# A change to a kernel

A Trainium2 kernel in Tile. Each change is traced through the code before it is run; then its result is given, and at the end why.

## The inputs

From the reference program:

~~~python
D_MODEL = 2048
BATCH = 1
SEQ = 256
DEPTH = 1
MIX_W = D_MODEL // 2
M_HEADS = 4
M_DH = MIX_W // M_HEADS
M_CONV = 4
M_CHUNK = 128
DA_HEADS = 8
DA_DH = MIX_W // (2 * DA_HEADS)
SB_HEADS = 8
SB_DH = MIX_W // SB_HEADS
Q_BLOCK = 128
N_BRANCH = 3
D_FF = ((8 * D_MODEL // 3 + 255) // 256) * 256
FF_CONV = 3
N_MOD = 6
EPS = 1e-6
IN_SIZES = (MIX_W, MIX_W, MIX_W, MIX_W, M_HEADS, M_HEADS,
            MIX_W, MIX_W, MIX_W,
            MIX_W, MIX_W, MIX_W,
            D_MODEL, D_MODEL, D_MODEL)
N_IN = sum(IN_SIZES)
kernel_name = "hybrid_mlstm_diffattn_stickbreak_convffn"
_drawn_inputs = setup_inputs
def setup_inputs(seed: int = 0) -> dict:
    key = jax.random.key(seed)
    ks = jax.random.split(key, 24)
    nrm = jax.random.normal
    L, D = DEPTH, D_MODEL
    return {
        "x": nrm(ks[0], (BATCH, SEQ, D), jnp.float32),
        "c": nrm(ks[1], (BATCH, D), jnp.float32),
        "w_ada": nrm(ks[2], (L, D, N_MOD * D), jnp.float32) * (0.5 * D ** -0.5),
        "b_ada": nrm(ks[3], (L, N_MOD * D), jnp.float32) * 0.02,
        "g_mix": 1.0 + 0.02 * nrm(ks[4], (L, D), jnp.float32),
        "g_ffn": 1.0 + 0.02 * nrm(ks[5], (L, D), jnp.float32),
        "w_in": nrm(ks[6], (L, D, N_IN), jnp.float32) * D ** -0.5,
        "b_gate_if": jnp.concatenate([0.1 * nrm(ks[7], (L, M_HEADS), jnp.float32),
                                      3.0 + 0.5 * nrm(ks[8], (L, M_HEADS), jnp.float32)], axis=-1),
        "w_mconv": nrm(ks[9], (L, M_CONV, 2 * MIX_W), jnp.float32) * M_CONV ** -0.5,
        "g_mout": 1.0 + 0.02 * nrm(ks[10], (L, M_HEADS, M_DH), jnp.float32),
        "g_dq": 1.0 + 0.02 * nrm(ks[11], (L, DA_DH), jnp.float32),
        "g_dk": 1.0 + 0.02 * nrm(ks[12], (L, DA_DH), jnp.float32),
        "lam_q1": 0.1 * nrm(ks[13], (L, DA_DH), jnp.float32),
        "lam_k1": 0.1 * nrm(ks[14], (L, DA_DH), jnp.float32),
        "lam_q2": 0.1 * nrm(ks[15], (L, DA_DH), jnp.float32),
        "lam_k2": 0.1 * nrm(ks[16], (L, DA_DH), jnp.float32),
        "g_dsub": 1.0 + 0.02 * nrm(ks[17], (L, 2 * DA_DH), jnp.float32),
        "w_branch": nrm(ks[18], (L, N_BRANCH, MIX_W, D), jnp.float32) * MIX_W ** -0.5,
        "w_out": nrm(ks[19], (L, D, D), jnp.float32) * D ** -0.5,
        "w_up": nrm(ks[20], (L, D, 2 * D_FF), jnp.float32) * D ** -0.5,
        "w_ffconv": nrm(ks[21], (L, FF_CONV, D_FF), jnp.float32) * FF_CONV ** -0.5,
        "w_down": nrm(ks[22], (L, D_FF, D), jnp.float32) * D_FF ** -0.5,
    }
def setup_inputs(seed=0):
    import zlib
    import numpy as np
    out = dict(_drawn_inputs(seed))
    spreads = {}
    factors = {'g_mix': 8.0,
     'g_ffn': 8.0,
     'g_mout': 8.0,
     'g_dq': 8.0,
     'g_dk': 8.0,
     'lam_q1': 8.0,
     'lam_k1': 8.0,
     'lam_q2': 8.0,
     'lam_k2': 8.0,
     'g_dsub': 8.0}
    for name, (base, spread) in spreads.items():
        noise = np.random.default_rng([zlib.crc32(name.encode()), seed]).standard_normal(out[name].shape)
        drawn = base * np.exp(spread * noise) if base else spread * noise
        out[name] = __import__('jax').numpy.asarray(drawn.astype(out[name].dtype))
    for name, factor in factors.items():
        out[name] = (out[name] * factor).astype(out[name].dtype)
    return out
~~~

## The kernel

This version passes the check below. Parts that the changes do not touch are left out, as marked.

~~~python
# ... lines 1 to 6 stand in the diff
from concourse.masks import make_identity
from concourse._compat import with_exitstack
F32 = mybir.dt.float32
F32R = mybir.dt.float32r
AF = mybir.ActivationFunctionType
ALU = mybir.AluOpType
AX = mybir.AxisListType
PSUM = bass.MemoryType.PSUM
P = 128
S = 256
NT = S // P
D = 2048
KD = D // P
MW = 1024
KM = MW // P
DFF = 5632
MH = 4
MDH = 256
HEADS = 8
EPS = 1e-6
LAM_INIT = 0.8 - 0.6 * math.exp(-0.3 * 0)
BIG = 3.0e38
C_MQ, C_MK, C_MV, C_MO = 0, 1024, 2048, 3072
C_IF = 4096
C_SQ, C_SK, C_SV = 7176, 8200, 9224
C_GM, C_GD, C_GS = 10248, 12296, 14344
# ... lines 33 to 39 left out
):
    nc = tc.nc
    x2d, out2d = x[0], out[0]
    w_ada, w_in, w_out, w_up, w_down = w_ada[0], w_in[0], w_out[0], w_up[0], w_down[0]
# ... lines 44 to 62 stand in the diff
    ident = const.tile([P, P], F32, name="ident")
# ... lines 64 to 69 stand in the diff
        nc.gpsimd.affine_select(out=m, in_=m, compare_op=cmp, fill=fill, base=0,
                                pattern=[[step, P]], channel_multiplier=chan)
        return m
    tri = masked("tri", 1.0, 0.0, 1, -1, ALU.is_gt)
    mstrict = masked("mstrict", 1.0, 0.0, -1, 1, ALU.is_gt)
    mcausal = masked("mcausal", 1.0, 0.0, -1, 1, ALU.is_ge)
    mdiff = masked("mdiff", BIG, -BIG, 1, -1, ALU.is_ge)
# ... lines 77 to 139 stand in the diff
            try:
                next(queue[0])
                done += 1
            except StopIteration:
                queue.popleft()
    def drain(queue):
        pump(queue, 1 << 30)
# ... lines 147 to 231 stand in the diff
    def split(hi, lo, src):
        A.copy(hi, src)
        V.tensor_tensor(lo, src, hi.bitcast(F32), ALU.subtract)
    hh = slots.tile([P, KD, S], F32R, tag="hh", name="hh")
    hl = slots.tile([P, KD, S], F32R, tag="hl", name="hl")
    hact = (lambda kt: hh[:, kt, :], lambda kt: hl[:, kt, :])
# ... lines 238 to 241 left out
        for tt in range(NT):
# ... lines 243 to 246 left out
    def norm_x(xt):
        ss = const.tile([P, NT], F32, name="ss1")
        sqd = slot(0, "sqd")
        for tt in range(NT):
            A.activation(sqd, xt[tt], AF.Square, accum_out=ss[:, tt:tt + 1])
        A.activation(ss, ss, AF.Sqrt, scale=1.0 / D, bias=eps_c)
        V.reciprocal(ss, ss)
        for tt in range(NT):
            A.activation(xt[tt], xt[tt], AF.Copy, scale=ss[:, tt:tt + 1])
        for k2 in range(KD // 2):
            pb = bank("pxt")
            for j in range(2):
                for tt in range(NT):
# ... lines 260 to 285 stand in the diff
        return lambda b: [(slice(0, 512), t[:, b * MW + ch * 512:b * MW + (ch + 1) * 512])]
    def dest_D(i):
        def f(b):
            pieces = []
            for lo_, hi_, t in ((0, 8, None), (8, 1032, dq), (1032, 2056, dk), (2056, 3080, dv)):
# ... lines 291 to 293 left out
                if t is None:
                    d = zif[:, b, s_:e_]
                else:
                    d = t[:, b * MW + s_ - lo_:b * MW + e_ - lo_]
# ... lines 298 to 305 stand in the diff
    for ch in range(2):
        first.append(("F", C_SK + ch * 512, 512, dest_F(skT, ch), 1.0))
    for ch in range(2):
# ... lines 309 to 359 stand in the diff
                A.activation(e4[:, j, :], e4[:, j, :], AF.Exp, scale=-1.0)
# ... lines 361 to 370 stand in the diff
                    V.tensor_tensor(sp[:, c0:c0 + P], sp[:, c0:c0 + P], mstrict, ALU.mult)
                yield
                pu = bank("pu")
                T.matmul(pu[:, 0:384], lhsT=tri, rhs=sp, start=True, stop=False)
# ... lines 375 to 379 left out
                yield
                po = bank("po")
                T.matmul(po[:, 0:S], lhsT=sv[:, h * P:(h + 1) * P], rhs=z[:, 0:S], start=True, stop=False)
                T.matmul(po[:, P:S], lhsT=sv[:, MW + h * P:MW + (h + 1) * P], rhs=z[:, 256:384], start=False, stop=True)
# ... lines 384 to 390 stand in the diff
            V.tensor_reduce(rs[:, i], sq.rearrange("p (t g d) -> p t g d", t=NT, d=64), AX.X, ALU.add)
            yield
        A.activation(rs, rs, AF.Sqrt, scale=1.0 / 64, bias=eps_c)
        V.reciprocal(rs, rs)
        yield
        qT, kT = slot(0, "qdT"), slot(1, "kdT")
        for i, (t, dst, g) in enumerate(((dq, qT, gdq_c), (dk, kT, gdk_c))):
# ... lines 398 to 403 left out
            for h2 in range(4):
                pb = bank("pdt")
                for j in range(2):
                    for tt in range(NT):
                        h = 2 * h2 + j
                        T.transpose(pb[:, j * S + tt * P:j * S + (tt + 1) * P],
# ... lines 410 to 416 stand in the diff
            sc, nm = [], tmp.tile([P, 2, 2], F32, tag="nm", name="nm")
            sm = tmp.tile([P, 2, 2], F32, tag="sm", name="sm")
            pcs = [bank("psc0"), bank("psc1")]
            for cc in range(2):
                cp = slice(cc * 64, cc * 64 + 64)
                T.matmul(pcs[cc][:, 0:P], lhsT=qT[cp, hs:hs + P], rhs=kT[cp, hs:hs + P], start=True, stop=True)
# ... lines 423 to 429 stand in the diff
                A.copy(t[:, P:S], pcs[cc][:, P:S])
                V.tensor_reduce(nm[:, cc, 0:1], t[:, 0:P], AX.X, ALU.max, negate=True)
                V.tensor_reduce(nm[:, cc, 1:2], t[:, P:384], AX.X, ALU.max, negate=True)
                sc.append(t)
# ... lines 434 to 441 left out
            for tt, cs in enumerate((slice(0, P), slice(P, 384))):
                V.tensor_scalar(a_[:, cs], a_[:, cs], sm[:, 0, tt:tt + 1], None, ALU.mult)
                V.scalar_tensor_tensor(a_[:, cs], sc[1][:, cs], sm[:, 1, tt:tt + 1], a_[:, cs], ALU.mult, ALU.add)
            yield
# ... lines 446 to 460 stand in the diff
        diff.out = (lambda kt: oh[:, kt, :], lambda kt: ol[:, kt, :])
        sq2 = slot(0, "dsq2")
        ro = const.tile([P, NT * HEADS], F32, name="ro")
        A.activation(sq2, od, AF.Square)
        V.tensor_reduce(ro, sq2.rearrange("p (g d) -> p g d", d=P), AX.X, ALU.add)
        yield
        A.activation(ro, ro, AF.Sqrt, scale=1.0 / P, bias=eps_c)
# ... lines 468 to 474 left out
    def to_features(tok, oh, ol, gcol):
        for h2 in range(KM // 2):
# ... lines 477 to 482 left out
            for j in range(2):
                h = 2 * h2 + j
                g = gcol(h)
                src = pb[:, j * S:(j + 1) * S]
# ... lines 487 to 489 left out
    def mlstm(mqT, mkT, sig):
# ... lines 491 to 505 left out
        A.activation(le, le, AF.Exp, scale=-1.0)
        A.activation(le, le, AF.Ln, bias=1.0)
# ... lines 508 to 523 left out
        a_c = const.tile([P, NT, MH], F32, name="a_c")
# ... lines 525 to 528 left out
        num = slot(0, "num")
        numv = num.rearrange("p (t h d) -> p t h d", t=NT, h=MH)
        den = const.tile([P, NT, MH], F32, name="den")
        ssq = const.tile([P, NT, MH], F32, name="ssq")
# ... lines 533 to 539 stand in the diff
            for c0 in (0, 256):
                V.tensor_tensor(ex[:, c0:c0 + P], ex[:, c0:c0 + P], mcausal, ALU.mult)
            yield
            psc = bank("psc")
# ... lines 544 to 568 left out
        A.activation(ssq, ssq, AF.Sqrt, scale=1.0 / MDH, bias=eps_c)
# ... lines 570 to 573 left out
        for tt in range(NT):
            for h in range(MH):
                V.scalar_tensor_tensor(numv[:, tt, h, :], numv[:, tt, h, :], ssq[:, tt, h:h + 1],
                                       sigv[:, tt, h, :], ALU.mult, ALU.mult)
            yield
        oh = slots.tile([P, KM, S], F32R, tag="s1", name="omh")
        ol = slots.tile([P, KM, S], F32R, tag="s2", name="oml")
# ... lines 581 to 639 stand in the diff
                for sft in (1, 2, 3):
                    V.scalar_tensor_tensor(yf[:, sft:S], src[:, 0:S - sft], wc(3 - sft), yf[:, sft:S],
                                           ALU.mult, ALU.add)
            for b in range(2):
                sg = wide("sg")
                yb = y[:, b * 512:(b + 1) * 512]
                A.activation(sg, yb, AF.Sigmoid)
                V.tensor_tensor(yb, yb, sg, ALU.mult)
# ... lines 648 to 677 stand in the diff
                k = 4 * ch + 2 * k2 + j
# ... lines 679 to 718 stand in the diff
                for sft in (1, 2):
                    V.scalar_tensor_tensor(yf[:, sft:S], src[:, 0:S - sft], wc(2 - sft), yf[:, sft:S],
                                           ALU.mult, ALU.add)
            for b in range(2):
                sg = wide("sg")
                A.activation(sg, y[b], AF.Sigmoid)
                V.tensor_tensor(y[b], y[b], sg, ALU.mult)
            tick()
# ... lines 727 to 733 stand in the diff
        drain(ada)
        act = (lambda kt: ath[kt // 8][:, kt % 8, :], lambda kt: atl[kt // 8][:, kt % 8, :])
        for n in range(4):
            acc = gemm("T", act, w_down, c0 * 512, n * 512, 512, 0, 4 * (c1 - c0))
# ... lines 738 to 744 stand in the diff
            tick()
_INS = ['x', 'c', 'w_ada', 'b_ada', 'g_mix', 'g_ffn', 'w_in', 'b_gate_if', 'w_mconv', 'g_mout', 'g_dq', 'g_dk',
        'lam_q1', 'lam_k1', 'lam_q2', 'lam_k2', 'g_dsub', 'w_branch', 'w_out', 'w_up', 'w_ffconv', 'w_down']
_OUTS = [((1, 256, 2048), 'float32')]
def kernel(**inputs):
# ... lines 750 to 756 left out
    for name in _INS:
        a = _np.ascontiguousarray(inputs[name])
        arrays[f"in_{name}_dram"] = a
        args.append(nc.dram_tensor(f"in_{name}_dram", a.shape, _mybir.dt.from_np(a.dtype), kind="ExternalInput").ap())
# ... lines 761 to 767 stand in the diff
    return got[0]
~~~

## The check

Each version is built for the chip and then run in the instruction-level simulator with its race detector on. The run must end, and the outputs must be finite and agree with the reference within bounds. A version can fail by a data race, a semaphore race, a deadlock, NaN or inf, wrong values, a read of memory that it has not written, or a refusal by the build. The simulator fills memory that was never written with NaN and refuses most reads of bytes that still belong to an earlier tile. Tile gives a tile its slot at its first write; tiles of one tag take their slots in the order in which the code first writes them, while other ready work may be reordered; a deadlock over slots is found when the kernel is built. The race detector takes semaphore waits and drains, with what follows from them, as order. Queue order serves between TensorE's matmuls and transposes, except in the row-tile case below; on another engine it does not order a compute instruction's write after an earlier compute instruction's read, whatever the distance. It also counts as data races, when nothing orders them, two engines on one PSUM bank and 32-partition quadrant, reads included; two matmuls from different row tiles of one tiling mode into one bank and quadrant; and two Pool instructions in which different Q7 cores both read or both write the same 16 partitions, the cores being counted from each operand's start partition. A wait on an engine's compute instruction covers its earlier compute instructions. Most reads of SBUF or PSUM bytes last written under another tensor's name are refused, padding included.

## Change 1, to the kernel above

~~~diff
--- before.py
+++ after.py
@@ -1,6 +1,6 @@
 import math
 from collections import deque
-from contextlib import ExitStack
+from contextlib import ExitStack, nullcontext
 import concourse.bass as bass
 import concourse.tile as tile
 from concourse import mybir
@@ -44,19 +44,23 @@
     w_branch = w_branch[0]
     const = ctx.enter_context(tc.tile_pool(name="const", bufs=1))
     slots = ctx.enter_context(tc.tile_pool(name="slots", bufs=1))
-    rawp = ctx.enter_context(tc.tile_pool(name="rawp", bufs=4))
-    hip = ctx.enter_context(tc.tile_pool(name="hip", bufs=2))
-    lop = ctx.enter_context(tc.tile_pool(name="lop", bufs=2))
-    accp = ctx.enter_context(tc.tile_pool(name="accp", bufs=2))
+    rawp = ctx.enter_context(tc.tile_pool(name="rawp", bufs=3))
+    adap = ctx.enter_context(tc.tile_pool(name="adap", bufs=3))
+    hip = ctx.enter_context(tc.tile_pool(name="hip", bufs=4))
+    lop = ctx.enter_context(tc.tile_pool(name="lop", bufs=4))
     tmp = ctx.enter_context(tc.tile_pool(name="tmp", bufs=2))
-    gp = ctx.enter_context(tc.tile_pool(name="gp", bufs=2, space=PSUM))
+    gp = ctx.enter_context(tc.tile_pool(name="gp", bufs=3, space=PSUM))
     mx = ctx.enter_context(tc.tile_pool(name="mx", bufs=4, space=PSUM))
-    def slot(i, name, n=2048):
+    adaps = ctx.enter_context(tc.tile_pool(name="adaps", bufs=1, space=PSUM))
+    def slot(i, name):
+        n = NT * MH * (MDH + 1) if i == 2 else 2048
         return slots.tile([P, n], F32, tag=f"s{i}", name=name)
     def bank(name):
         return mx.tile([P, 512], F32, tag="mx", name=name)
     def wide(name):
-        return tmp.tile([P, 512], F32, tag="wide", name=name, bufs=5)
+        return tmp.tile([P, 512], F32, tag="wide", name=name, bufs=3)
+    def sidewide(name):
+        return tmp.tile([P, 512], F32, tag="sidewide", name=name, bufs=4)
     def small(name):
         return tmp.tile([P, 256], F32, tag="small", name=name, bufs=3)
     V, A, T = nc.vector, nc.scalar, nc.tensor
@@ -64,6 +68,8 @@
     make_identity(nc, ident)
     ones = const.tile([P, P], F32, name="ones")
     nc.gpsimd.memset(ones, 1.0)
+    ones_r = const.tile([P, P], F32R, name="ones_r")
+    A.copy(ones_r, ones)
     def masked(name, base, fill, chan, step, cmp):
         m = const.tile([P, P], F32, name=name)
         nc.gpsimd.memset(m, base)
@@ -77,63 +83,70 @@
     eps_c = const.tile([P, 1], F32, name="eps_c")
     nc.gpsimd.memset(eps_c, EPS)
     rows = slot(2, "rows")
-    crow = rows[0:KD, 0:P]
+    crow, csig, rowsA = rows[0:KD, 0:P], rows[0:KD, P:2 * P], rows[0:80, 2 * P:3 * P]
     nc.sync.dma_start(crow, c[0].rearrange("(k p) -> k p", p=P))
-    rowsA = rows[0:43, 256:384]
+    A.activation(csig, crow, AF.Sigmoid)
+    b_rows = b_ada[0].rearrange("(k p) -> k p", p=P)
     nc.scalar.dma_start(rowsA[0:16], g_mix[0].rearrange("(k p) -> k p", p=P))
-    nc.scalar.dma_start(rowsA[16:32], g_ffn[0].rearrange("(k p) -> k p", p=P))
-    nc.scalar.dma_start(rowsA[32:40], g_mout[0].rearrange("h (k p) -> (h k) p", p=P))
-    nc.scalar.dma_start(rowsA[40:41], g_dsub)
-    for r in range(2):
-        nc.scalar.dma_start(rowsA[41:42, r * 64:(r + 1) * 64], g_dq)
-        nc.scalar.dma_start(rowsA[42:43, r * 64:(r + 1) * 64], g_dk)
-    rowsB = rows[0:64, 384:512]
-    nc.scalar.dma_start(rowsB, w_mconv[0].rearrange("j (k p) -> (j k) p", p=P))
-    NF = DFF // P
-    rowsC = rows[0:NF, 512:896].rearrange("k (j p) -> k j p", j=3)
-    nc.scalar.dma_start(rowsC, w_ffconv[0].rearrange("j (k p) -> k j p", p=P))
-    bif = const.tile([MH, 2], F32, name="bif")
-    nc.scalar.dma_start(bif, b_gate_if.rearrange("o (g h) -> h (o g)", h=MH))
-    lamv = rows[0:1, 896:1152].rearrange("o (v d) -> o v d", v=4)
-    for i, lv in enumerate((lam_q1, lam_k1, lam_q2, lam_k2)):
-        nc.scalar.dma_start(lamv[:, i, :], lv)
-    csig = rows[0:KD, P:2 * P]
-    A.activation(csig, crow, AF.Sigmoid)
+    nc.scalar.dma_start(rowsA[16:48], b_rows[0:32])
+    nc.scalar.dma_start(rowsA[48:80], b_rows[48:80])
     V.tensor_tensor(csig, csig, crow, ALU.mult)
     pc = bank("pc")
     T.transpose(pc[:, 0:KD], csig, ident[:KD, :KD])
-    ccol = const.tile([P, KD], F32, name="ccol")
-    V.tensor_copy(ccol, pc[:, 0:KD])
-    pv = bank("pv")
-    T.transpose(pv[:, 0:43], rowsA, ident[:43, :43])
-    T.transpose(pv[:, 43:107], rowsB, ident[:64, :64])
-    for j in range(3):
-        T.transpose(pv[:, 107 + 44 * j:151 + 44 * j], rowsC[:, j, :], ident[:NF, :NF])
-    cols = const.tile([P, 239], F32, name="cols")
-    A.copy(cols, pv[:, 0:239])
-    gmix_c, gffn_c = cols[:, 0:16], cols[:, 16:32]
-    gmout_c = cols[:, 32:40]
-    mconv_c = cols[:, 43:107]
-    ffconv_c = cols[:, 107:239]
-    gsub_c = const.tile([P, 1], F32, name="gsub_c")
-    V.tensor_scalar(gsub_c, cols[:, 40:41], 1.0 - LAM_INIT, None, ALU.mult)
-    gdq_c = const.tile([P, 1], F32, name="gdq_c")
-    V.tensor_scalar(gdq_c, cols[:, 41:42], 64.0 ** -0.5, None, ALU.mult)
-    gdk_c = cols[:, 42:43]
-    lp = rows[0:1, 1152:1280].rearrange("o (v d) -> o v d", v=2)
-    V.tensor_tensor(lp, lamv[:, 0::2, :], lamv[:, 1::2, :], ALU.mult)
-    ls = const.tile([1, 2], F32, name="ls")
-    V.tensor_reduce(ls, lp, AX.X, ALU.add)
-    A.activation(ls, ls, AF.Exp)
-    nl = const.tile([1, 1], F32, name="nl")
-    V.scalar_tensor_tensor(nl, ls[:, 1:2], -LAM_INIT, ls[:, 0:1], ALU.add, ALU.subtract)
-    plam = bank("plam")
-    T.matmul(plam[:, 0:1], lhsT=ones[0:1, :], rhs=nl, start=True, stop=True)
+    T.transpose(pc[:, KD:KD + 80], rowsA, ident[:80, :80])
+    colsA = const.tile([P, KD + 80], F32, name="colsA")
+    V.tensor_copy(colsA[:, 0:KD], pc[:, 0:KD])
+    V.tensor_copy(colsA[:, KD:KD + 80], pc[:, KD:KD + 80])
+    ccol, gmix_c = colsA[:, 0:16], colsA[:, 16:32]
+    bsh1_c, bsc1_c, bsh2_c, bsc2_c = (colsA[:, 32 + 16 * i:48 + 16 * i] for i in range(4))
+    for b_c in (bsc1_c, bsc2_c):
+        V.tensor_scalar(b_c, b_c, 1.0, None, ALU.add)
+    NF = DFF // P
+    cols = const.tile([P, 223], F32, name="cols")
+    gffn_c, gmout_c = cols[:, 0:16], cols[:, 16:24]
+    gsub_c, gdq_c, gdk_c = cols[:, 24:25], cols[:, 25:26], cols[:, 26:27]
+    mconv_c = cols[:, 27:91]
+    ffconv_c = cols[:, 91:223]
+    bif = const.tile([MH, 2], F32, name="bif")
     nlam = const.tile([P, 1], F32, name="nlam")
-    V.tensor_copy(nlam, plam[:, 0:1])
+    def late_vectors():
+        rows = slot(3, "rows2")
+        rowsB, rowsC = rows[0:27, 0:P], rows[0:64, P:2 * P]
+        rowsD = rows[0:NF, 2 * P:5 * P].rearrange("k (j p) -> k j p", j=3)
+        ld = nc.sync.dma_start
+        ld(rowsB[0:16], g_ffn[0].rearrange("(k p) -> k p", p=P))
+        ld(rowsB[16:24], g_mout[0].rearrange("h (k p) -> (h k) p", p=P))
+        ld(rowsB[24:25], g_dsub)
+        for r in range(2):
+            ld(rowsB[25:26, r * 64:(r + 1) * 64], g_dq)
+            ld(rowsB[26:27, r * 64:(r + 1) * 64], g_dk)
+        ld(rowsC, w_mconv[0].rearrange("j (k p) -> (j k) p", p=P))
+        ld(rowsD, w_ffconv[0].rearrange("j (k p) -> k j p", p=P))
+        ld(bif, b_gate_if.rearrange("o (g h) -> h (o g)", h=MH))
+        lamv = rows[0:1, 640:896].rearrange("o (v d) -> o v d", v=4)
+        for i, lv in enumerate((lam_q1, lam_k1, lam_q2, lam_k2)):
+            ld(lamv[:, i, :], lv)
+        pv = bank("pv")
+        T.transpose(pv[:, 0:27], rowsB, ident[:27, :27])
+        T.transpose(pv[:, 27:91], rowsC, ident[:64, :64])
+        for j in range(3):
+            T.transpose(pv[:, 91 + NF * j:91 + NF * (j + 1)], rowsD[:, j, :], ident[:NF, :NF])
+        A.copy(cols, pv[:, 0:223])
+        V.tensor_scalar(gsub_c, gsub_c, 1.0 - LAM_INIT, None, ALU.mult)
+        V.tensor_scalar(gdq_c, gdq_c, 64.0 ** -0.5, None, ALU.mult)
+        lp = rows[0:1, 896:1024].rearrange("o (v d) -> o v d", v=2)
+        V.tensor_tensor(lp, lamv[:, 0::2, :], lamv[:, 1::2, :], ALU.mult)
+        ls = const.tile([1, 2], F32, name="ls")
+        V.tensor_reduce(ls, lp, AX.X, ALU.add)
+        A.activation(ls, ls, AF.Exp)
+        nl = const.tile([1, 1], F32, name="nl")
+        V.scalar_tensor_tensor(nl, ls[:, 1:2], -LAM_INIT, ls[:, 0:1], ALU.add, ALU.subtract)
+        plam = bank("plam")
+        T.matmul(plam[:, 0:1], lhsT=ones[0:1, :], rhs=nl, start=True, stop=True)
+        V.tensor_copy(nlam, plam[:, 0:1])
     side = deque()
     ada = deque()
-    state = {"credit": 0.0, "side": 0.0}
+    state = {"ada": 0.0, "side": 0.0, "split": None, "load": None, "hold": None}
     def pump(queue, n):
         done = 0
         while queue and done < n:
@@ -147,85 +160,130 @@
     rates = {"ada": 0.0, "side": 1.0}
     def tick():
         for key, queue in (("ada", ada), ("side", side)):
-            state[key] = state.get(key, 0.0) + rates[key]
+            state[key] += rates[key]
             n = int(state[key])
             state[key] -= n
             pump(queue, n)
-    def ada_acc(col0):
-        acc = accp.tile([P, 512], F32, tag="acc", name=f"acc{col0}")
-        nc.gpsimd.memset(acc, 0.0)
-        nc.scalar.dma_start(acc[0:1, :], b_ada[0:1, col0:col0 + 512])
+    def ada_mac(accs, raw, kt0, nk):
+        for k in range(nk):
+            kt = kt0 + k
+            acc = accs[kt % len(accs)]
+            if kt < len(accs):
+                V.tensor_scalar(acc, raw[:, k, :], ccol[:, kt:kt + 1], None, ALU.mult)
+            else:
+                V.scalar_tensor_tensor(acc, raw[:, k, :], ccol[:, kt:kt + 1], acc, ALU.mult, ALU.add)
+    def partition_sums(acc):
+        pm = adaps.tile([P, 512], F32, tag="adaps", name="pm")
+        for k in range(4):
+            T.transpose(pm[:, k * P:(k + 1) * P], acc[:, k * P:(k + 1) * P], ident)
+        sums = tmp.tile([P, 4], F32, tag="sums", name="sums")
+        V.tensor_reduce(sums, pm.rearrange("p (k f) -> p k f", k=4), AX.X, ALU.add)
+        return sums
+    def ada_first(k0):
+        accs = [adap.tile([P, 512], F32, tag="acc", name="acc", bufs=2)]
+        if k0 == 0:
+            accs.append(sidewide("acc2"))
         for q in range(4):
             raw = rawp.tile([P, 4, 512], F32, tag="raw", name="raw")
-            nc.sync.dma_start(raw, w_ada[q * 512:(q + 1) * 512, col0:col0 + 512]
-                              .rearrange("(k p) f -> p k f", p=P))
-            for k in range(4):
-                kt = 4 * q + k
-                V.scalar_tensor_tensor(acc, raw[:, k, :], ccol[:, kt:kt + 1], acc, ALU.mult, ALU.add)
+            for i in range(2):
+                c0 = i * D + k0 * P
+                nc.sync.dma_start(raw[:, :, i * 256:(i + 1) * 256], w_ada[q * 512:(q + 1) * 512, c0:c0 + 256]
+                                  .rearrange("(k p) f -> p k f", p=P))
+            ada_mac(accs, raw, 4 * q, 4)
+            yield
+        if k0 == 0:
+            V.tensor_tensor(accs[0], accs[0], accs[1], ALU.add)
+        pm = partition_sums(accs[0])
+        ks = slice(k0, k0 + 2)
+        V.tensor_tensor(b1[:, ks], pm[:, 0:2], bsh1_c[:, ks], ALU.add)
+        V.tensor_tensor(a1[:, ks], pm[:, 2:4], bsc1_c[:, ks], ALU.add)
+        V.tensor_tensor(a1[:, ks], a1[:, ks], gmix_c[:, ks], ALU.mult)
+        make_h(k0, k0 + 2)
+    def ada_late(comp, g):
+        acc = adap.tile([P, 512], F32, tag="acc", name="acc", bufs=2)
+        c0 = comp * D + g * 512
+        for q in range(8):
+            raw = adap.tile([P, 2, 512], F32, tag="ada", name="araw")
+            with tc.issue_after(state["load"].ins):
+                nc.sync.dma_start(raw, w_ada[q * 256:(q + 1) * 256, c0:c0 + 512].rearrange("(k p) f -> p k f", p=P))
+            with tc.issue_after(state["split"].ins):
+                ada_mac([acc], raw, 2 * q, 2)
             yield acc
-    def ada_columns(comp, g):
-        for acc in ada_acc(comp * D + g * 512):
-            yield None
-        pm = bank("pm")
-        for k in range(4):
-            T.matmul(pm[:, k:k + 1], lhsT=acc[:, k * P:(k + 1) * P], rhs=ones[:, 0:1], start=True, stop=True)
-        yield pm
-    def ada_scale_shift(sh, sc, g, gcol, a_c, b_c):
-        for pm in ada_columns(sc, g):
-            yield
-        V.scalar_tensor_tensor(a_c[:, 4 * g:4 * g + 4], pm[:, 0:4], 1.0, gcol[:, 4 * g:4 * g + 4], ALU.add, ALU.mult)
-        for pm in ada_columns(sh, g):
-            yield
-        V.tensor_copy(b_c[:, 4 * g:4 * g + 4], pm[:, 0:4])
+    def ada_columns(comp, bcol, dst, gcol=None):
+        for g in range(4):
+            for acc in ada_late(comp, g):
+                yield
+            pm = partition_sums(acc)
+            ks = slice(4 * g, 4 * g + 4)
+            V.tensor_tensor(dst[:, ks], pm[:, 0:4], bcol[:, ks], ALU.add)
+            if gcol is not None:
+                V.tensor_tensor(dst[:, ks], dst[:, ks], gcol[:, ks], ALU.mult)
     def ada_row(comp, dst):
         for g in range(4):
-            for acc in ada_acc(comp * D + g * 512):
+            for acc in ada_late(comp, g):
                 yield
-            pr = bank("pr")
-            T.matmul(pr, lhsT=ones, rhs=acc, start=True, stop=True)
+            br = adap.tile([P, 2, 512], F32, tag="ada", name="br")[:, 0, :]
+            c0 = comp * D + g * 512
+            nc.gpsimd.dma_start(br[0:1, :], b_ada[0:1, c0:c0 + 512])
+            V.tensor_tensor(acc[0:1, :], acc[0:1, :], br[0:1, :], ALU.add)
+            pr = adaps.tile([P, 512], F32, tag="adaps", name="pr")
+            parts = adap.tile([P, 2, 512], F32R, tag="ada", name="parts")
+            split(parts[:, 0, :], parts[:, 1, :], acc)
+            for i in range(2):
+                T.matmul(pr, lhsT=ones_r, rhs=parts[:, i, :], start=i == 0, stop=i == 1)
             A.copy(dst[:, g * 512:(g + 1) * 512], pr)
     a1 = const.tile([P, KD], F32, name="a1")
     b1 = const.tile([P, KD], F32, name="b1")
     a2 = const.tile([P, KD], F32, name="a2")
     b2 = const.tile([P, KD], F32, name="b2")
-    def weights(rows, n):
-        raw = rawp.tile([P, 4, 512], F32, tag="raw", name="raw")
-        nc.sync.dma_start(raw[:, :, :n], rows.rearrange("(k p) f -> p k f", p=P))
-        hi = hip.tile([P, 4, 512], F32R, tag="hi", name="hi")
-        lo = lop.tile([P, 4, 512], F32R, tag="lo", name="lo")
-        A.copy(hi[:, :, :n], raw[:, :, :n])
-        V.tensor_tensor(lo[:, :, :n], raw[:, :, :n], hi[:, :, :n].bitcast(F32), ALU.subtract)
-        return hi, lo
-    def gemm(orient, act, W, row0, col0, n, kt0, kt1, last_evac=None, mov0=0):
-        acc = gp.tile([P, 2, 512], F32, tag="gp", name="gp")
+    def weights(rows, nk, n, hold=None):
+        if nk == 2:
+            raw = adap.tile([P, 2, 512], F32, tag="ada", name="raw2")
+        else:
+            raw = rawp.tile([P, 4, 512], F32, tag="raw", name="raw")
+        state["load"] = nc.sync.dma_start(raw[:, :nk, :n], rows.rearrange("(k p) f -> p k f", p=P))
+        his, los = [], []
+        for k0 in range(0, nk, 2):
+            hi = hip.tile([P, 2, 512], F32R, tag="hi", name="hi")
+            lo = lop.tile([P, 2, 512], F32R, tag="lo", name="lo")
+            A.copy(hi[:, :, :n], raw[:, k0:k0 + 2, :n])
+            with tc.issue_after(hold.ins) if hold else nullcontext():
+                state["split"] = V.tensor_tensor(lo[:, :, :n], raw[:, k0:k0 + 2, :n], hi[:, :, :n].bitcast(F32),
+                                                 ALU.subtract)
+            his.append(hi)
+            los.append(lo)
+        return his, los
+    def gemm(orient, act, W, row0, col0, n, kt0, kt1, hold=None):
+        acc = [gp.tile([P, 512], F32, tag="gp", name="gp") for _ in range(2)]
         ah, al = act
+        started, left = set(), {}
+        nt = 2 if orient == "T" else n // P
+        per = 1 if orient == "T" else 2
+        def mms(t, ks, s0, wh, wl):
+            if orient == "T":
+                o, sl = acc[t][:, :n], slice(t * P, (t + 1) * P)
+            else:
+                o, sl = acc[t // 2][:, (t % 2) * S:(t % 2 + 1) * S], slice(t * P, (t + 1) * P)
+            for w, acts in ((wh, (ah, al)), (wl, (ah,))):
+                for k in ks:
+                    wk = w[k // 2][:, k % 2, :]
+                    for a in acts:
+                        b = t // per
+                        start = b not in started
+                        started.add(b)
+                        kw = dict(start=start, stop=s0 + k == kt1 - 1 and w is wl, skip_group_check=True)
+                        if orient == "T":
+                            T.matmul(o, lhsT=a(s0 + k)[:, sl], rhs=wk[:, :n], **kw)
+                        else:
+                            T.matmul(o, lhsT=wk[:, sl], rhs=a(s0 + k), **kw)
         for s0 in range(kt0, kt1, 4):
+            nk = min(4, kt1 - s0)
             r0 = row0 + s0 * P
-            wh, wl = weights(W[r0:r0 + 512, col0:col0 + n], n)
-            first, last = s0 == kt0, s0 + 4 >= kt1
-            if orient == "T":
-                for tt in range(NT):
-                    o = acc[:, tt, :n]
-                    ts = slice(tt * P, (tt + 1) * P)
-                    for k in range(4):
-                        kt = s0 + k
-                        T.matmul(o, lhsT=ah(kt)[:, ts], rhs=wh[:, k, :n], start=first and k == 0, stop=False)
-                        T.matmul(o, lhsT=al(kt)[:, ts], rhs=wh[:, k, :n], start=False, stop=False)
-                    for k in range(4):
-                        T.matmul(o, lhsT=ah(s0 + k)[:, ts], rhs=wl[:, k, :n], start=False,
-                                 stop=last and k == 3)
-            else:
-                for f in range(n // P):
-                    o = acc[:, f // 2, (f % 2) * S:(f % 2 + 1) * S]
-                    fs = slice(f * P, (f + 1) * P)
-                    for k in range(4):
-                        kt = s0 + k
-                        T.matmul(o, lhsT=wh[:, k, fs], rhs=ah(kt), start=first and k == 0 and f % 2 == 0,
-                                 stop=False, skip_group_check=True)
-                        T.matmul(o, lhsT=wh[:, k, fs], rhs=al(kt), start=False, stop=False, skip_group_check=True)
-                    for k in range(4):
-                        T.matmul(o, lhsT=wl[:, k, fs], rhs=ah(s0 + k), start=False,
-                                 stop=last and k == 3, skip_group_check=True)
+            wh, wl = weights(W[r0:r0 + nk * P, col0:col0 + n], nk, n, hold if s0 > kt0 else None)
+            last = s0 + nk >= kt1
+            for ks in ([range(nk)] if last else [range(k0, k0 + 2) for k0 in range(0, nk, 2)]):
+                for t in range(nt):
+                    mms(t, ks, s0, wh, wl)
             if not last:
                 tick()
         return acc
@@ -260,26 +318,20 @@
                     k = 2 * k2 + j
                     T.transpose(pb[:, j * S + tt * P:j * S + (tt + 1) * P], xt[tt][:, k * P:(k + 1) * P], ident)
             A.copy(xnT[k2 // 4][:, (k2 % 4) * 512:(k2 % 4 + 1) * 512], pb)
-    def make_h(g):
-        for k in range(4):
-            kt = 4 * g + k
+    def make_h(kt0, kt1):
+        for kt in range(kt0, kt1):
             t = small("ht")
             V.tensor_scalar(t, xnT_k(kt), a1[:, kt:kt + 1], b1[:, kt:kt + 1], ALU.mult, ALU.add)
             split(hh[:, kt, :], hl[:, kt, :], t)
-    ada_groups = [ada_scale_shift(0, 1, g, gmix_c, a1, b1) for g in range(4)]
-    next(ada_groups[0])
     xt = load_x()
-    for _ in range(3):
-        next(ada_groups[0])
+    h0 = ada_first(0)
+    next(h0)
     norm_x(xt)
-    for _ in ada_groups[0]:
+    for _ in h0:
         pass
-    make_h(0)
-    sqT, skT, sv = slot(0, "sqT"), slot(1, "skT"), slot(2, "sv")
+    sqT, skT, sv = slot(0, "sqT"), slot(1, "skT"), slot(2, "sv")[:, 0:2048]
     dq, dk, dv = slot(5, "dq"), slot(6, "dk"), slot(7, "dv")
     zif = const.tile([P, NT, 8], F32, name="zif")
-    mv = slots.tile([P, NT, MH, MDH + 1], F32, tag="s10", name="mv")
-    nc.gpsimd.memset(mv[:, :, :, MDH:MDH + 1], 1.0)
     def dest_F(t, ch):
         return lambda b: [(slice(0, 512), t[:, ch * 1024 + b * 512:ch * 1024 + (b + 1) * 512])]
     def dest_T(t, ch):
@@ -298,8 +350,7 @@
                 pieces.append((slice(s_ - i * 440, e_ - i * 440), d))
             return pieces
         return f
-    def dest_V(ch):
-        return lambda b: [(slice(0, 512), mv[:, b, 2 * ch:2 * ch + 2, 0:MDH])]
+    NE = 12
     first = []
     for ch in range(2):
         first.append(("F", C_SQ + ch * 512, 512, dest_F(sqT, ch), 128.0 ** -0.5))
@@ -309,51 +360,54 @@
         first.append(("T", C_SV + ch * 512, 512, dest_T(sv, ch), 1.0))
     for i in range(7):
         first.append(("T", C_IF + 440 * i, 440, dest_D(i), 1.0))
-    for ch in range(2):
-        first.append(("T", C_MV + ch * 512, 512, dest_V(ch), 1.0))
     def shaped(src, dst):
         return src.rearrange("p (a b) -> p a b", a=dst.shape[1]) if len(dst.shape) == 3 else src
-    def partial(ci, kt0, kt1):
+    def partial(ci, kt0, kt1, on_pool=True):
         orient, col0, n, dest, scale = first[ci]
         acc = gemm(orient, hact, w_in, 0, col0, n, kt0, kt1)
         for b in range(2):
+            if kt0 and on_pool:
+                t = wide("part")
+                A.activation(t[:, :n], acc[b][:, :n], AF.Copy, scale=scale)
             for cs, d in dest(b):
-                src = shaped(acc[:, b, cs], d)
                 if kt0 == 0:
-                    A.activation(d, src, AF.Copy, scale=scale)
+                    A.activation(d, shaped(acc[b][:, cs], d), AF.Copy, scale=scale)
+                elif on_pool:
+                    nc.gpsimd.tensor_tensor(d, d, shaped(t[:, cs], d), ALU.add)
                 else:
-                    V.scalar_tensor_tensor(d, src, scale, d, ALU.mult, ALU.add)
+                    V.scalar_tensor_tensor(d, shaped(acc[b][:, cs], d), scale, d, ALU.mult, ALU.add)
         tick()
+    ada.extend(ada_first(k0) for k0 in range(2, KD, 2))
+    rates["ada"] = 0.4
+    for ci in range(10):
+        partial(ci, 0, 2)
+    for ci in range(10):
+        partial(ci, 2, 4)
+    with tc.issue_after(state["load"].ins):
+        late_vectors()
     rates["ada"] = 0.8
-    ada.append(ada_groups[1])
-    for ci in range(10):
+    for ci in range(10, 13):
         partial(ci, 0, 4)
+    for ci in range(13):
+        partial(ci, 4, 8)
+    for ci in range(NE):
+        partial(ci, 8, 12)
     drain(ada)
-    make_h(1)
-    ada.extend([ada_groups[2], ada_groups[3]])
-    for ci in range(10):
-        partial(ci, 4, 8)
-    for ci in range(10, 15):
-        partial(ci, 0, 8)
-    drain(ada)
-    make_h(2)
-    make_h(3)
-    rates["ada"] = 0.0
     def stick():
         oh = slots.tile([P, KM, S], F32R, tag="s3", name="osh")
         ol = slots.tile([P, KM, S], F32R, tag="s4", name="osl")
         stick.out = (lambda kt: oh[:, kt, :], lambda kt: ol[:, kt, :])
-        e8, z8 = slot(8, "e8"), slot(9, "z8")
-        for b0 in range(0, HEADS, 4):
+        ez = slot(9, "ez")
+        for b0 in range(0, HEADS, 2):
             zs = []
-            e4 = e8[:, 0:1536].rearrange("p (j t) -> p j t", j=4)
-            for j in range(4):
+            e4 = ez[:, 0:768].rearrange("p (j t) -> p j t", j=2)
+            for j in range(2):
                 h = b0 + j
                 pz = bank("pz")
                 hs = h * S
                 T.matmul(pz[:, 0:256], lhsT=skT[:, hs:hs + P], rhs=sqT[:, hs:hs + S], start=True, stop=True)
                 T.matmul(pz[:, 256:384], lhsT=skT[:, hs + P:hs + S], rhs=sqT[:, hs + P:hs + S], start=True, stop=True)
-                z = z8[:, j * 384:(j + 1) * 384]
+                z = ez[:, 768 + j * 384:768 + (j + 1) * 384]
                 V.tensor_copy(z, pz[:, 0:384])
                 zs.append(z)
                 A.activation(e4[:, j, :], z, AF.Abs)
@@ -361,10 +415,10 @@
                 yield
             A.activation(e4, e4, AF.Ln, bias=1.0)
             yield
-            for j in range(4):
+            for j in range(2):
                 h = b0 + j
                 z = zs[j]
-                sp = wide("sp")[:, 0:384]
+                sp = sidewide("sp")[:, 0:384]
                 V.scalar_tensor_tensor(sp, z, 0.0, e4[:, j, :], ALU.max, ALU.add)
                 V.scalar_tensor_tensor(z, z, 0.0, e4[:, j, :], ALU.min, ALU.subtract)
                 for c0 in (0, 256):
@@ -384,7 +438,7 @@
                 split(oh[:, h, :], ol[:, h, :], po[:, 0:S])
                 yield
     def diff():
-        sq = slot(2, "dsq")
+        sq = slot(2, "dsq")[:, 0:2048]
         rs = const.tile([P, 2, NT, 16], F32, name="rs")
         for i, t in enumerate((dq, dk)):
             A.activation(sq, t, AF.Square)
@@ -410,7 +464,7 @@
                                     t[:, tt * MW + h * P:tt * MW + (h + 1) * P], ident)
                 A.activation(dst[:, h2 * 512:(h2 + 1) * 512], pb, AF.Copy, scale=g)
                 yield
-        od = slot(2, "od")
+        od = slot(2, "od")[:, 0:2048]
         odv = od.rearrange("p (t h d) -> p t h d", t=NT, h=HEADS)
         for h in range(HEADS):
             hs = h * S
@@ -423,7 +477,7 @@
                 T.matmul(pcs[cc][:, P:384], lhsT=qT[cp, hs + P:hs + S], rhs=kT[cp, hs:hs + S], start=True, stop=True)
             md = mdiff.unsqueeze(1).broadcast_to([P, 2, P])
             for cc in range(2):
-                t = wide("dsc")[:, 0:384]
+                t = sidewide("dsc")[:, 0:384]
                 tv3 = t.rearrange("p (b s) -> p b s", s=P)
                 pv3 = pcs[cc][:, 0:384].rearrange("p (b s) -> p b s", s=P)
                 V.tensor_tensor(tv3[:, 0::2, :], pv3[:, 0::2, :], md, ALU.min)
@@ -446,15 +500,14 @@
             pa = bank("pa")
             for b in range(3):
                 T.transpose(pa[:, b * P:(b + 1) * P], a_[:, b * P:(b + 1) * P], ident)
-            aT = wide("aT")[:, 0:384]
+            aT = sidewide("aT")[:, 0:384]
             A.copy(aT, pa[:, 0:384])
             yield
-            po = bank("pod")
             v_ = lambda st: dv[:, st * MW + h * P:st * MW + (h + 1) * P]
-            T.matmul(po[:, 0:P], lhsT=aT[:, 0:P], rhs=v_(0), start=True, stop=True)
-            T.matmul(po[:, P:S], lhsT=aT[:, P:256], rhs=v_(0), start=True, stop=False)
-            T.matmul(po[:, P:S], lhsT=aT[:, 256:384], rhs=v_(1), start=False, stop=True)
-            A.copy(odv[:, :, h, :], po[:, 0:S].rearrange("p (t d) -> p t d", t=NT))
+            T.matmul(pa[:, 0:P], lhsT=aT[:, 0:P], rhs=v_(0), start=True, stop=True)
+            T.matmul(pa[:, P:S], lhsT=aT[:, P:256], rhs=v_(0), start=True, stop=False)
+            T.matmul(pa[:, P:S], lhsT=aT[:, 256:384], rhs=v_(1), start=False, stop=True)
+            A.copy(odv[:, :, h, :], pa[:, 0:S].rearrange("p (t d) -> p t d", t=NT))
             yield
         oh = slots.tile([P, KM, S], F32R, tag="s6", name="odh")
         ol = slots.tile([P, KM, S], F32R, tag="s7", name="odl")
@@ -533,7 +586,7 @@
         for h in range(MH):
             pm_ = bank("pmb")
             T.matmul(pm_[:, 0:S], lhsT=sel[:, h, :], rhs=M, start=True, stop=True)
-            ex = wide("ex")[:, 0:384]
+            ex = sidewide("ex")[:, 0:384]
             V.tensor_scalar(ex[:, 0:S], pm_[:, 0:S], a_c[:, 0, h:h + 1], 0.0, ALU.subtract, ALU.max)
             V.tensor_scalar(ex[:, S:384], pm_[:, P:S], a_c[:, 1, h:h + 1], 0.0, ALU.subtract, ALU.max)
             A.activation(ex, ex, AF.Exp, scale=-1.0)
@@ -581,59 +634,76 @@
         mlstm.out = (lambda kt: oh[:, kt, :], lambda kt: ol[:, kt, :])
         yield from to_features(num, oh, ol, lambda h: gmout_c[:, h:h + 1])
     mg = []
+    def mg_of(ch, b):
+        return mg[ch // 2][:, (ch % 2) * 1024 + b * 512:(ch % 2) * 1024 + (b + 1) * 512]
+    def gates(col_g, ch, dst):
+        acc = gemm("F", hact, w_in, 0, col_g + ch * 512, 512, 0, KD)
+        for b in range(2):
+            A.activation(dst(ch, b), acc[b], AF.Sigmoid)
+        tick()
     def branch(bi, col_g, act, order):
         for ch in range(4):
-            acc = gemm("F", hact, w_in, 0, col_g + ch * 512, 512, 0, KD)
-            sg = [wide("sg"), wide("sg")]
-            for b in range(2):
-                A.activation(sg[b], acc[:, b, :], AF.Sigmoid)
-            tick()
+            if order == 0:
+                sg = [mg_of(ch, 0), mg_of(ch, 1)]
+            else:
+                sg = [wide("sg"), wide("sg")]
+                gates(col_g, ch, lambda c_, b: sg[b])
             accb = gemm("F", act, w_branch[bi], 0, ch * 512, 512, 0, KM)
             for b in range(2):
-                d = mg[ch // 2][:, (ch % 2) * 1024 + b * 512:(ch % 2) * 1024 + (b + 1) * 512]
-                sgb = sg[b]
-                if order == 0:
-                    V.tensor_tensor(d, accb[:, b, :], sgb, ALU.mult)
-                else:
-                    V.tensor_tensor(sgb, accb[:, b, :], sgb, ALU.mult)
-                    V.tensor_tensor(d, d, sgb, ALU.add)
+                d = mg_of(ch, b)
+                V.tensor_tensor(sg[b], accb[b], sg[b], ALU.mult)
+                if order:
+                    V.tensor_tensor(d, d, sg[b], ALU.add)
                 if order == 2:
                     h0 = (ch % 2) * 4 + 2 * b
                     split(mgh[ch // 2][:, h0:h0 + 2, :], mgl[ch // 2][:, h0:h0 + 2, :],
                           d.rearrange("p (a t) -> p a t", a=2))
             tick()
-    rates["ada"] = 0.36
-    gt1 = [None]
-    gt2 = [None]
+    rates["ada"] = 0.0
     def ada_rest():
-        for g in range(4):
-            yield from ada_scale_shift(3, 4, g, gffn_c, a2, b2)
-        gt1[0] = slot(10, "gt1", NT * MH * (MDH + 1))
-        yield from ada_row(2, gt1[0])
-    for ci in range(15):
-        partial(ci, 8, 16)
+        yield from ada_columns(3, bsh2_c, b2)
+        yield from ada_columns(4, bsc2_c, a2, gffn_c)
+    ada.append(ada_rest())
+    rates["side"] = 2.4
+    for ci in range(13):
+        partial(ci, 12 if ci < NE else 8, 16, on_pool=False)
         if ci == 5:
             side.append(stick())
+    rates["side"] = 2.0
+    rates["ada"] = 0.9
+    mg.append(slot(8, "mg0"))
+    for ch in range(2):
+        gates(C_GS, ch, mg_of)
     drain(side)
-    mg += [slot(8, "mg0"), slot(9, "mg1")]
-    rates["side"] = 3.0
-    ada.append(ada_rest())
+    mg.append(slot(9, "mg1"))
     side.append(diff())
+    rates["side"] = 3.4
+    for ch in range(2, 4):
+        gates(C_GS, ch, mg_of)
     branch(2, C_GS, stick.out, 0)
     drain(side)
     sig = slot(5, "sig")
+    rates["ada"] = 1.2
     for ch in range(2):
         acc = gemm("T", hact, w_in, 0, C_MO + ch * 512, 512, 0, KD)
         for tt in range(NT):
-            A.activation(sig[:, tt * MW + ch * 512:tt * MW + (ch + 1) * 512], acc[:, tt, :], AF.Sigmoid)
+            A.activation(sig[:, tt * MW + ch * 512:tt * MW + (ch + 1) * 512], acc[tt], AF.Sigmoid)
+        tick()
+    mv = slots.tile([P, NT, MH, MDH + 1], F32, tag="s2", name="mv")
+    nc.gpsimd.memset(mv[:, :, :, MDH:MDH + 1], 1.0)
+    for ch in range(2):
+        acc = gemm("T", hact, w_in, 0, C_MV + ch * 512, 512, 0, KD)
+        for tt in range(NT):
+            A.copy(mv[:, tt, 2 * ch:2 * ch + 2, 0:MDH], acc[tt].rearrange("p (h d) -> p h d", h=2))
         tick()
     mqT, mkT = slot(3, "mqT"), slot(4, "mkT")
+    rates["ada"] = 0.2
     for t, col0, f0 in ((mqT, C_MQ, 0), (mkT, C_MK, 8)):
         for ch in range(2):
             acc = gemm("F", hact, w_in, 0, col0 + ch * 512, 512, 0, KD)
             y = t[:, ch * 1024:(ch + 1) * 1024]
             for f in range(4):
-                src = acc[:, f // 2, (f % 2) * S:(f % 2 + 1) * S]
+                src = acc[f // 2][:, (f % 2) * S:(f % 2 + 1) * S]
                 yf = y[:, f * S:(f + 1) * S]
                 wc = lambda j: mconv_c[:, j * 16 + f0 + ch * 4 + f:j * 16 + f0 + ch * 4 + f + 1]
                 A.activation(yf, src, AF.Copy, scale=wc(3))
@@ -648,30 +718,47 @@
             tick()
     side.append(mlstm(mqT, mkT, sig))
     rates["side"] = 2.0
+    rates["ada"] = 0.9
     branch(1, C_GD, diff.out, 1)
     drain(side)
     mgh = [slots.tile([P, 8, S], F32R, tag=f"s{i}", name=f"mgh{i}") for i in (3, 4)]
     mgl = [slots.tile([P, 8, S], F32R, tag=f"s{i}", name=f"mgl{i}") for i in (5, 6)]
-    x2 = [slot(0, "x2a"), slot(7, "x2b")]
-    for tt in range(NT):
-        nc.scalar.dma_start(x2[tt], x2d[tt * P:(tt + 1) * P, :])
+    gt1 = slot(0, "gt1")
+    ada.append(ada_row(2, gt1))
+    rates["ada"] = 1.4
     branch(0, C_GM, mlstm.out, 2)
     drain(ada)
+    x2 = [slot(1, "x2a")[:, 0:D], slot(2, "x2b")[:, 0:D]]
+    for tt in range(NT):
+        nc.gpsimd.dma_start(x2[tt], x2d[tt * P:(tt + 1) * P, :])
     mact = (lambda kt: mgh[kt // 8][:, kt % 8, :], lambda kt: mgl[kt // 8][:, kt % 8, :])
     xT = [slot(8, "xTa"), slot(9, "xTb")]
     ss2 = const.tile([P, NT, 4], F32, name="ss2")
+    r2 = const.tile([P, NT], F32, name="r2")
     for ch in range(4):
         acc = gemm("T", mact, w_out, 0, ch * 512, 512, 0, KD)
         cs = slice(ch * 512, (ch + 1) * 512)
         for tt in range(NT):
             t = wide("t512")
-            V.tensor_tensor(t, acc[:, tt, :], gt1[0][:, cs], ALU.mult)
+            V.tensor_tensor(t, acc[tt], gt1[:, cs], ALU.mult)
             V.tensor_tensor(x2[tt][:, cs], x2[tt][:, cs], t, ALU.add)
             A.activation(t, x2[tt][:, cs], AF.Square, accum_out=ss2[:, tt, ch:ch + 1])
+            if ch == 2 and tt == 1:
+                A.activation(r2[:, 0:1], ss2[:, 1, 2:3], AF.Sqrt)
+            if ch == 3:
+                r = r2[:, tt:tt + 1]
+                V.tensor_reduce(r, ss2[:, tt, :], AX.X, ALU.add)
+                A.activation(r, r, AF.Sqrt, scale=1.0 / D, bias=eps_c)
+                V.reciprocal(r, r)
+                dg = small("dg")[:, 0:P]
+                state["hold"] = V.tensor_scalar(dg, ident, r, None, ALU.mult)
+                if tt == 0:
+                    prb = bank("prb")
+                T.matmul(prb[:, tt * P:(tt + 1) * P], lhsT=ones, rhs=dg, start=True, stop=True)
         for k2 in range(2):
             pb = bank("px2")
-            for j in range(2):
-                for tt in range(NT):
+            for tt in range(NT):
+                for j in range(2):
                     k = 4 * ch + 2 * k2 + j
                     T.transpose(pb[:, j * S + tt * P:j * S + (tt + 1) * P], x2[tt][:, k * P:(k + 1) * P], ident)
             for j in range(2):
@@ -679,40 +766,33 @@
                 A.activation(xT[k // 8][:, (k % 8) * S:(k % 8 + 1) * S], pb[:, j * S:(j + 1) * S], AF.Copy,
                              scale=a2[:, k:k + 1])
         tick()
-    r2 = const.tile([P, NT], F32, name="r2")
-    V.tensor_reduce(r2, ss2, AX.X, ALU.add)
-    A.activation(r2, r2, AF.Sqrt, scale=1.0 / D, bias=eps_c)
-    V.reciprocal(r2, r2)
-    prb = bank("prb")
-    for tt in range(NT):
-        dg = small("dg")[:, 0:P]
-        V.tensor_scalar(dg, ident, r2[:, tt:tt + 1], None, ALU.mult)
-        T.matmul(prb[:, tt * P:(tt + 1) * P], lhsT=ones, rhs=dg, start=True, stop=True)
-    rbc = small("rbc")
-    A.copy(rbc, prb[:, 0:S])
     hh2 = slots.tile([P, KD, S], F32R, tag="hh", name="hh2")
     hl2 = slots.tile([P, KD, S], F32R, tag="hl", name="hl2")
     h2act = (lambda kt: hh2[:, kt, :], lambda kt: hl2[:, kt, :])
-    for k4 in range(4):
-        u = xT[k4 // 2][:, (k4 % 2) * 1024:(k4 % 2 + 1) * 1024].rearrange("p (k t) -> p k t", k=4)
-        V.tensor_tensor(u, u, rbc.unsqueeze(1).broadcast_to([P, 4, S]), ALU.mult)
-        for j in range(4):
-            k = 4 * k4 + j
-            A.activation(hh2[:, k, :], u[:, j, :], AF.Identity, bias=b2[:, k:k + 1])
-            V.scalar_tensor_tensor(hl2[:, k, :], u[:, j, :], b2[:, k:k + 1], hh2[:, k, :].bitcast(F32),
-                                   ALU.add, ALU.subtract)
-    gt2[0] = slot(8, "gt2")
-    ada.append(ada_row(5, gt2[0]))
-    rates["ada"] = 0.4
+    lows = []
+    for k in range(0, KD, 2):
+        u = xT[k // 8][:, (k % 8) * S:(k % 8 + 2) * S].rearrange("p (k t) -> p k t", k=2)
+        with tc.issue_after(lows[-3].ins if len(lows) > 2 else state["hold"].ins):
+            V.tensor_tensor(u, u, prb[:, 0:S].unsqueeze(1).broadcast_to([P, 2, S]), ALU.mult)
+        for j in range(2):
+            b = b2[:, k + j:k + j + 1]
+            A.activation(hh2[:, k + j, :], u[:, j, :], AF.Identity, bias=b)
+            lows.append(V.scalar_tensor_tensor(hl2[:, k + j, :], u[:, j, :], b, hh2[:, k + j, :].bitcast(F32),
+                                               ALU.add, ALU.subtract))
+    state["hold"] = lows[5]
+    gt2 = slot(8, "gt2")
+    rates["ada"] = 0.8
     NCH = DFF // 512
     for half, (c0, c1) in enumerate(((0, 6), (6, NCH))):
-        ath = [slots.tile([P, 8, S], F32R, tag=f"s{i}", name=f"ath{i}") for i in (1, 2, 3)]
-        atl = [slots.tile([P, 8, S], F32R, tag=f"s{i}", name=f"atl{i}") for i in (4, 5, 6)]
+        ath = [slots.tile([P, 8, S], F32R, tag=f"s{i}", name=f"ath{i}") for i in (0, 3, 4)]
+        atl = [slots.tile([P, 8, S], F32R, tag=f"s{i}", name=f"atl{i}") for i in (5, 6, 7)]
         for ch in range(c0, c1):
-            accg = gemm("F", h2act, w_up, 0, ch * 512, 512, 0, KD)
+            if ch == 1:
+                ada.append(ada_row(5, gt2))
+            accg = gemm("F", h2act, w_up, 0, ch * 512, 512, 0, KD, hold=state["hold"] if ch == 0 else None)
             y = [wide("y"), wide("y")]
             for f in range(4):
-                src = accg[:, f // 2, (f % 2) * S:(f % 2 + 1) * S]
+                src = accg[f // 2][:, (f % 2) * S:(f % 2 + 1) * S]
                 yf = y[f // 2][:, (f % 2) * S:(f % 2 + 1) * S]
                 wc = lambda j: ffconv_c[:, j * 44 + ch * 4 + f:j * 44 + ch * 4 + f + 1]
                 A.activation(yf, src, AF.Copy, scale=wc(2))
@@ -727,7 +807,7 @@
             accu = gemm("F", h2act, w_up, 0, DFF + ch * 512, 512, 0, KD)
             i, j0 = (ch - c0) // 2, ((ch - c0) % 2) * 4
             for b in range(2):
-                V.tensor_tensor(y[b], accu[:, b, :], y[b], ALU.mult)
+                V.tensor_tensor(y[b], accu[b], y[b], ALU.mult)
                 ks = slice(j0 + 2 * b, j0 + 2 * b + 2)
                 split(ath[i][:, ks, :], atl[i][:, ks, :], y[b].rearrange("p (a t) -> p a t", a=2))
             tick()
@@ -738,7 +818,7 @@
             cs = slice(n * 512, (n + 1) * 512)
             for tt in range(NT):
                 t = wide("t512")
-                V.tensor_tensor(t, acc[:, tt, :], gt2[0][:, cs], ALU.mult)
+                V.tensor_tensor(t, acc[tt], gt2[:, cs], ALU.mult)
                 V.tensor_tensor(x2[tt][:, cs], x2[tt][:, cs], t, ALU.add)
                 if half == 1:
                     nc.scalar.dma_start(out2d[tt * P:(tt + 1) * P, cs], x2[tt][:, cs])
@@ -761,7 +841,7 @@
     for i, (shape, dtype) in enumerate(_OUTS):
         dt = _mybir.dt.from_np(_np.dtype(dtype))
         args.append(nc.dram_tensor(f"out_{i}_dram", shape, dt, kind="ExternalOutput").ap())
-    with _tile.TileContext(nc) as tc:
+    with _tile.TileContext(nc, schedule_with_timeline_sim=True) as tc:
         kernel_body(tc, *args)
     r = _run(nc, [arrays], core_ids=[0])
     got = tuple(r.results[0][f"out_{i}_dram"] for i in range(len(_OUTS)))
~~~

### Trace

1. Hunks in order.
- Import of `nullcontext`.
- Pools: `rawp` 4 to 3, new `adap`, `hip`/`lop` at 4 half-size tiles, `accp` gone, `gp` 3 one-bank tiles, new one-bank `adaps`; `slot(2)` is 2056 wide; `wide` 3, `sidewide` 4.
- `ones_r`, and a split of the vector loads into `colsA` early and `cols` late (`late_vectors`, tag s3).
- `state`/`tick`; new `ada_mac`, `partition_sums`, `ada_first`, `ada_late`; rewritten `ada_columns`, `ada_row`.
- `weights` and `gemm` with `nk` of 2 or 4 and a `started` set per bank.
- `make_h(kt0, kt1)`, called inside `ada_first`.
- `partial` with a Pool add; the schedule of partials becomes 0-2, 2-4, 4-8, 8-12 and the rest.
- `stick` two heads at a time in s9, `diff` reuses `pa`, `gates`, `mv` in s2, `gt1` in s0, `x2` in s1/s2, `r2` in the w_out loop, `hold` edges, FFN tags 0,3,4 / 5,6,7.
- `schedule_with_timeline_sim=True`.

2. PSUM: `gp` 3 + `mx` 4 + `adaps` 1 = 8 banks of 512 fp32, which is all eight.

3. SBUF bytes per partition, changed tags: rawp −8192, ada +12288, acc 4096 for 4096, hi/lo equal, wide −4096, sidewide +8192, s10 −8224, s2 +32. The sum is 0. Constants: `ones_r` +512, `colsA` +384, `ccol` −64, `cols` −64, two single columns −64 and `sums` +64, about +0.8 KiB. Part of the constants stands in left-out lines, so the total cannot be formed.

4. `gemm` accumulation. Orientation F: `b = t // per` with per 2, so t=0 starts bank 0 and t=1 goes without `start`. The Trainium skill's page on PSUM says the first start clears the bits of the whole bank, and a later matmul overwrites where the bit is clear. Columns 256:512 have clear bits when t=1 first writes them, so they are overwritten, then accumulated. Orientation T has one bank per t. This is sound.

5. `colsA` indices: row r of `rowsA` lands in column 16+r. Rows 0-15 give `gmix_c` 16:32; rows 16-47 are b_ada rows 0-31 (shift 0, scale 1); rows 48-79 are b_ada rows 48-79 (components 3, 4). All 80 rows are written before the transpose. `ada_first` takes `pm[:, 0:2]` as shift and `pm[:, 2:4]` as scale, matching `c0 = i * D + k0 * P`.

6. `ada_first(0)`: `next(h0)` runs q=0, and `for _ in h0: pass` runs the other trips and the tail, including `make_h(0, 2)`. After it, `hh` and `hl` hold kt 0 and 1 only. That suffices for `partial(ci, 0, 2)`.

7. Question: who writes kt 2 and 3 before `partial(ci, 2, 4)` reads them? The only writer is `make_h(k0, k0 + 2)` at the end of `ada_first(2)`, which sits in the `ada` queue. That generator yields four times (q = 0..3), so its tail runs only at a fifth `next`.

8. Count of pumps. `rates["ada"] = 0.4`. In `partial(ci, 0, 2)`, `gemm` has s0=0, nk=2, `last = s0 + nk >= kt1` true, so its inner `tick()` does not run; one tick comes at the end of `partial`. The balance over ten ticks is .4, .8, 1.2 (pump), .6, 1.0 (pump), .4, .8, 1.2 (pump), .6, 1.0 (pump). Rounding cannot yield more than int(4.0) = 4 pumps. Each pump of n=1 does one `next(queue[0])`, then `done` is 1 and the loop ends.

9. After the first loop `ada_first(2)` has therefore returned from its fourth yield. Its partition sums, `a1[:, 2:4]`, `b1[:, 2:4]` and `make_h(2, 4)` have not been emitted. No `drain(ada)` stands between the two loops; the lines are
`for ci in range(10): partial(ci, 0, 2)` directly followed by `for ci in range(10): partial(ci, 2, 4)`.

10. First trip of the second loop: `partial(0, 2, 4)` calls `gemm` with kt0=2, kt1=4. `mms` emits `T.matmul(o, lhsT=wk[:, sl], rhs=a(s0 + k), **kw)` with s0+k=2, that is `hh[:, 2, :]`, then `hl[:, 2, :]`. `weights` pumps nothing. In program order no write of these columns precedes the read. Tile derives dependencies from accesses already traced, so the later `split` becomes a write after this read and cannot supply the value. The fifth pump falls on tick 13, at the end of ci=2, so ci 0, 1 and 2 all read unwritten columns.

11. Could an earlier tile have filled them? Tags "hh" and "hl" belong to these tiles alone until `hh2`, `hl2`, and nothing printed clears them. `hact` is printed as plain views, `lambda kt: hh[:, kt, :]`; it triggers no generator. Lines 238 to 241 are left out, but a fill there would have no purpose in the earlier kernel.

12. The same shortage recurs. The second loop adds 4 pumps, and three partials at 0.8 add 2, making 10 before `partial(0, 4, 8)`. Finishing `ada_first(6)` needs the thirteenth pump, because an exhausted generator's `next` is not counted. kt 6 and 7 are read unwritten. Before `partial(0, 8, 12)` the count is about 20 and `ada_first(10)` ends at the 21st. Only the later `drain(ada)` finishes the rest.

13. Remaining places, briefly. Slots: `mv` in s2 follows `od` after `drain(side)`; `oml` in s2 is written after the reads of `mv` that form `num`; `x2a`/`x2b` follow branch 0, which reads s1/s2; `gt2` in s8 follows the xT reads. `wide` holds y, y and sg, exactly 3. `issue_after` always names an earlier instruction. `rows2` in s3 depends on where `xnT` lives, in left-out lines; no conclusion is drawn. The Pool add reads SBUF only. No fault is shown among these.

14. Ranking: the read in step 10 is certain on every schedule and comes early in the run. The bytes were never written, so the simulator would meet NaN fill or refuse the read at that matmul, before any output exists. Forecast: failure by a read of unwritten memory.

Verdict before the run: it reads memory that it has not written, or goes out of bounds (chance of passing: 5 in 100).

### Result

The version read memory that it had not written, or went out of bounds.

~~~text
RuntimeError: Attempt to read data for sbuf tensor hh_132 (id: 23) accessed memory that's uninitialized
~~~

## Trying a fix

Steps 7 to 10 found this fault: the message's `hh_132` (id 23) is the `hh` tile, whose columns 2 and 3 only the tail of `ada_first(2)` writes. Step 12 names the same shortage for later columns. A repair can tie each `partial` to the columns that it reads, whatever the rates.

~~~diff
--- before.py
+++ after.py
@@ -147,5 +147,5 @@
     side = deque()
     ada = deque()
-    state = {"ada": 0.0, "side": 0.0, "split": None, "load": None, "hold": None}
+    state = {"ada": 0.0, "side": 0.0, "split": None, "load": None, "hold": None, "ready": 0}
     def pump(queue, n):
         done = 0
@@ -200,4 +200,5 @@
         V.tensor_tensor(a1[:, ks], a1[:, ks], gmix_c[:, ks], ALU.mult)
         make_h(k0, k0 + 2)
+        state["ready"] = k0 + 2
     def ada_late(comp, g):
         acc = adap.tile([P, 512], F32, tag="acc", name="acc", bufs=2)
@@ -365,4 +366,6 @@
     def partial(ci, kt0, kt1, on_pool=True):
         orient, col0, n, dest, scale = first[ci]
+        while state["ready"] < kt1:
+            pump(ada, 1)
         acc = gemm(orient, hact, w_in, 0, col0, n, kt0, kt1)
         for b in range(2):
~~~

Each `partial` now pumps `ada` until `ready` reaches its `kt1`, so the fifth, thirteenth and twenty-first pumps precede the first reads of columns 2, 6 and 10. The queue holds pairs 2 to 14 in order, so the loop ends. The added pumps only move existing work earlier, without new tiles. The remaining risks are a slot order that changes, and a clash of `rows2` in s3 with `xnT`, whose place is not printed. Chance of passing: 82 in 100.

The patched version passed the check.

The run confirms that the patch cures the fault on the checker; the patched version was not run on a chip. It adds little beyond what the reads need: the `next` that ends a generator is not counted, so the pump that runs a tail also runs the first trip of the next generator. It gives up a little of the spreading: one extra pump before `partial(0, 2, 4)` and two before `partial(0, 4, 8)`, while the third guarded place already has enough. The forecast's clash of `rows2` with `xnT` was a guess at left-out lines, and the check found none.

## Why change 1 failed

The rule comes from the check's statement: a read of memory that nothing has written can fail the version. The missing producer comes from the code, since Tile can order a read only after writes that have been traced before it. The kernel before the change had `drain(ada)` and `make_h(1)` before `partial(ci, 4, 8)`. A chip would be harmed as well (not run): no instruction writes those columns before the matmul, so whatever SBUF holds would enter the sums.

The trace in hindsight. The forecast before the first run was right. Steps 7 to 10 decided it, and their count holds.

One sentence in step 12 is false: "Only the later `drain(ada)` finishes the rest." The seven queued generators need 28 counted pumps, and the 29th call runs the last tail. In the failing version's code the ticks reach 29 in the eleventh of the twelve `partial(ci, 8, 12)` calls, so that drain finds an empty queue.

The other shortages of step 12 recount correctly; the run stopped before them, and the loop in the patched version covers them as well. The space and `rows2` doubts rested on left-out lines; the patched version keeps those lines, so its pass closes them for the checker only.

To carry over. Where a producer generator is advanced by ticks and neither a drain nor a guard stands before its consumer, count the pumps up to the first consumer against the yields, plus the one further `next` that runs the generator's tail.
